# A change to a kernel

A Trainium2 kernel in raw Bass. Each change is traced through the code before it is run; then its result is given, and at the end why.

## The inputs

From the reference program:

~~~python
D_MODEL = 1024
BATCH = 1
SEQ = 512
DEPTH = 1
CHUNK = 64
RMS_EPS = 1e-6
SSD_HEADS = 16
SSD_HEAD_DIM = 64
SSD_INNER = SSD_HEADS * SSD_HEAD_DIM
SSD_GROUPS = 2
SSD_STATE = 128
CONV_K = 4
CONV_DIM = SSD_INNER + 2 * SSD_GROUPS * SSD_STATE
ATTN_HEADS = 16
ATTN_KV_HEADS = 4
ATTN_HEAD_DIM = 64
ATTN_WIDTH = ATTN_HEADS * ATTN_HEAD_DIM
KV_WIDTH = ATTN_KV_HEADS * ATTN_HEAD_DIM
WINDOW = 128
WINDOW_CHUNKS = WINDOW // CHUNK
BAND = WINDOW_CHUNKS * CHUNK
N_BRANCH = 2
IN_SPLITS = (SSD_INNER, CONV_DIM, SSD_HEADS, ATTN_WIDTH, KV_WIDTH, KV_WIDTH, N_BRANCH * D_MODEL)
IN_WIDTH = SSD_INNER + CONV_DIM + SSD_HEADS + ATTN_WIDTH + 2 * KV_WIDTH + N_BRANCH * D_MODEL
N_EXPERTS = 64
TOP_K = 6
N_ROUTE_GROUPS = 8
TOPK_GROUPS = 4
EXPERT_FF = 256
SHARED_FF = 256
ROUTE_SCALE = 2.5
kernel_name = "hybrid_ssd_swa_moe_adaln_block"
_drawn_inputs = setup_inputs
def setup_inputs(seed: int = 0) -> dict:
    key = jax.random.key(seed)
    ks = jax.random.split(key, 32)
    L, D = DEPTH, D_MODEL
    f32 = jnp.float32
    nrm = lambda k, shape, s: jax.random.normal(k, shape, f32) * s
    dt0 = jnp.exp(jax.random.uniform(ks[8], (L, SSD_HEADS), f32, np.log(1e-3), np.log(1e-1)))
    return {
        "x": nrm(ks[0], (BATCH, SEQ, D), 1.0),
        "c": nrm(ks[1], (BATCH, D), 1.0),
        "ada_w": nrm(ks[2], (L, D, 6 * D), 0.5 * D ** -0.5),
        "ada_b": nrm(ks[3], (L, 6 * D), 0.02),
        "norm1_g": 1.0 + nrm(ks[4], (L, D), 0.02),
        "w_in": nrm(ks[5], (L, D, IN_WIDTH), D ** -0.5),
        "conv_w": nrm(ks[6], (L, CONV_K, CONV_DIM), CONV_K ** -0.5),
        "conv_b": nrm(ks[7], (L, CONV_DIM), 0.02),
        "dt_bias": dt0 + jnp.log(-jnp.expm1(-dt0)),
        "a_log": jnp.log(jax.random.uniform(ks[9], (L, SSD_HEADS), f32, 1.0, 16.0)),
        "d_skip": 1.0 + nrm(ks[10], (L, SSD_HEADS), 0.1),
        "ssd_norm_g": 1.0 + nrm(ks[11], (L, SSD_INNER), 0.02),
        "attn_sinks": nrm(ks[12], (L, ATTN_HEADS), 0.5),
        "w_branch_ssd": nrm(ks[13], (L, SSD_INNER, D), SSD_INNER ** -0.5),
        "w_branch_attn": nrm(ks[14], (L, ATTN_WIDTH, D), ATTN_WIDTH ** -0.5),
        "w_out": nrm(ks[15], (L, D, D), D ** -0.5),
        "norm2_g": 1.0 + nrm(ks[16], (L, D), 0.02),
        "router_w": nrm(ks[17], (L, D, N_EXPERTS), D ** -0.5),
        "router_bias": nrm(ks[18], (L, N_EXPERTS), 0.01),
        "exp_w_gate": nrm(ks[19], (L, N_EXPERTS, D, EXPERT_FF), D ** -0.5),
        "exp_w_up": nrm(ks[20], (L, N_EXPERTS, D, EXPERT_FF), D ** -0.5),
        "exp_w_down": nrm(ks[21], (L, N_EXPERTS, EXPERT_FF, D), EXPERT_FF ** -0.5),
        "sh_w_gate": nrm(ks[22], (L, D, SHARED_FF), D ** -0.5),
        "sh_w_up": nrm(ks[23], (L, D, SHARED_FF), D ** -0.5),
        "sh_w_down": nrm(ks[24], (L, SHARED_FF, D), SHARED_FF ** -0.5),
        "final_g": 1.0 + nrm(ks[25], (D,), 0.02),
    }
def setup_inputs(seed=0):
    import zlib
    import numpy as np
    out = dict(_drawn_inputs(seed))
    spreads = {}
    factors = {'norm1_g': 3.068,
     'conv_b': 3.757,
     'ssd_norm_g': 10.93,
     'attn_sinks': 36.648,
     'final_g': 22.302,
     'd_skip': 34.236,
     'norm2_g': 3.753}
    for name, (base, spread) in spreads.items():
        noise = np.random.default_rng([zlib.crc32(name.encode()), seed]).standard_normal(out[name].shape)
        drawn = base * np.exp(spread * noise) if base else spread * noise
        out[name] = __import__('jax').numpy.asarray(drawn.astype(out[name].dtype))
    for name, factor in factors.items():
        out[name] = (out[name] * factor).astype(out[name].dtype)
    return out
~~~

## The kernel

This version passes the check below. Parts that the changes do not touch are left out, as marked.

~~~python
from contextlib import ExitStack
import concourse.bass as bass
from concourse import mybir
ALU = mybir.AluOpType
ACT = mybir.ActivationFunctionType
AX = mybir.AxisListType
F32 = mybir.dt.float32
U32 = mybir.dt.uint32
I32 = mybir.dt.int32
P = 128
SEQ = 512
D = 1024
T = SEQ // P
KC = D // P
# ... lines 15 to 20 left out
XBC = D + 2 * GROUPS * STATE
# ... lines 22 to 29 left out
OFF_XBC = D
# ... lines 31 to 39 left out
FF = 256
ROUTE_SCALE = 2.5
WB = 256
RING = 4
HALF = P // 2
SLOTS = 6
FIXED = 4
SINGLES = 20
PAIRED = SINGLES - FIXED
LAST = 6
SEQ0 = FIXED + 3 * PAIRED
KINDS = "FP" * FIXED + "SPSPSSP" * (PAIRED // 4)
BEFORE = len(KINDS)
NBLK = SEQ // HALF
NROW = SEQ * TOPK
NTAB = 2 * LAST + NROW // HALF + 2 * LAST
NONE = 65536.0
EMPTY = NBLK * NE
UNTIL_MERGED = 700
def plan():
    ranks = {"F": iter(range(FIXED)), "S": iter(range(FIXED, SINGLES)), "P": iter(range(SINGLES, SEQ0))}
    units = [[next(ranks[kind]) for _ in range(1 + (kind == "P"))] for kind in KINDS]
    used = [r for unit in units for r in unit] + list(range(SEQ0, NE))
    loads = list(range(FIXED)) + [r for r in used if r >= FIXED]
    slot, nth, refill = {}, {}, [[] for _ in units]
    for i, r in enumerate(loads):
        slot[r] = i if i < SLOTS else slot[used[i - SLOTS]]
        nth[r] = 1 + sum(slot[q] == slot[r] for q in loads[:i])
        if i >= SLOTS and r < SEQ0:
            refill[[used[i - SLOTS] in unit for unit in units].index(True)].append(r)
    return units, slot, nth, refill, loads[FIXED:SLOTS]
UNITS, SLOT, NTH, REFILL, FIRST = plan()
def hybrid_ssd_swa_moe_adaln_block(nc, a):
    w_in = a["w_in"][0].rearrange("(k p) c -> p k c", k=KC)
    w_ssd = a["w_branch_ssd"][0].rearrange("(p k) c -> p k c", k=KC)
    w_att = a["w_branch_attn"][0].rearrange("(k p) c -> p k c", k=KC)
    w_out = a["w_out"][0].rearrange("(k p) c -> p k c", k=KC)
    ada = a["ada_w"][0].rearrange("(p k) c -> p k c", k=KC)
    x_v = a["x"][0].rearrange("(t p) d -> p t d", p=P)
    blocks = [(w_in, OFF_XBC + WB * i) for i in range(XBC // WB)]
    blocks += [(w_in, OFF_Z + WB * i) for i in range(D // WB)]
    blocks += [(w_in, OFF_Q + WB * i) for i in range(D // WB)]
    blocks += [(w_in, OFF_K), (w_in, OFF_V)]
    blocks += [(w_ssd, WB * i) for i in range(D // WB)]
    for i in range(D // WB):
        blocks += [(w_in, OFF_G + WB * i), (w_in, OFF_G + D + WB * i), (w_att, WB * i)]
    blocks += [(w_out, WB * i) for i in range(D // WB)]
    BLK_Z = XBC // WB
    BLK_Q = BLK_Z + D // WB
    BLK_K = BLK_Q + D // WB
    BLK_V = BLK_K + 1
    BLK_S = BLK_V + 1
    BLK_M = BLK_S + D // WB
    BLK_OUT = BLK_M + 3 * (D // WB)
    JOB_XBC = 0
    JOB_Z = JOB_XBC + NXBC
    JOB_Q = JOB_Z + T * (D // WB)
    JOB_K = JOB_Q + PAIRS
    JOB_V = JOB_K + 2
    JOBS = JOB_V + T
    fills = iter(range(JOB_Q, JOBS))
    FILL = [[next(fills) for _ in range(2 if g in (0, 9) else 1)] for g in range(3 * T)]
    NVEC = 11
    NROWS = 5
# ... lines 104 to 109 stand in the diff
    w_up = a["exp_w_up"][0].rearrange("e (p k) f -> e p k f", k=KC)
    w_down = a["exp_w_down"][0].rearrange("e (p j) d -> e p j d", j=2)
    norm_d = nc.dram_tensor("norm_rows", [SEQ, D], F32, kind="Internal").ap()
    decay_d = nc.dram_tensor("decay_sums", [T, HEADS, P], F32, kind="Internal").ap()
    list_d = nc.dram_tensor("token_lists", [SEQ * NE, 4], F32, kind="Internal").ap()
    rows_d = nc.dram_tensor("expert_rows", [NROW, D], F32, kind="Internal").ap()
    out_v = a["out"][0].rearrange("(t p) d -> p t d", p=P)
    with ExitStack() as ctx:
        def tile(own, name, shape, dt=F32):
            return own.enter_context(nc.sbuf_tensor(name, shape, dt))
        def sem(name):
            return ctx.enter_context(nc.semaphore(name))
        h = tile(ctx, "h", [P, T, D])
        g2_row = tile(ctx, "g2_row", [P, D])
        mod2 = tile(ctx, "mod2", [P, 2, KC])
        ident = tile(ctx, "ident", [P, P])
        ones = tile(ctx, "ones", [P, P])
        tri = tile(ctx, "tri", [P, P])
        mhalf = tile(ctx, "mhalf", [P, 8])
        ps = ctx.enter_context(nc.psum_tensor("ps", [P, 8, BANK], F32))
        with ExitStack() as own:
            g1_row = tile(own, "g1_row", [P, D])
            work = tile(own, "work", [P, 3 * D])
            ring = tile(own, "ring", [P, RING, KC, WB])
            raw = tile(own, "raw", [P, NXBC, SEQ + TAPS - 1])
            n1T = tile(own, "n1T", [P, KC, SEQ])
            xbcT = tile(own, "xbcT", [P, NXBC, SEQ])
            siluz = tile(own, "siluz", [P, T, D])
            attT = tile(own, "attT", [P, PAIRS, SEQ])
            seg = tile(own, "seg", [P, HEADS, P])
            turned = tile(own, "turned", [P, PAIRS, P])
            btok = tile(own, "btok", [P, GROUPS * STATE])
            kdup = tile(own, "kdup", [P, KV, SEQ])
            v_even = tile(own, "v_even", [P, T, KV * HD])
            v_odd = tile(own, "v_odd", [P, T - 1, KV * HD])
            alibi = tile(own, "alibi", [P, PAIRS, P])
            state = tile(own, "state", [P, D])
            w_dt = tile(own, "w_dt", [P, KC, HEADS])
            vec = tile(own, "vec", [P, 64])
            cb = tile(own, "cb", [P, GROUPS, P])
            vrows = tile(own, "vrows", [5 * NXBC + 3 * KC, P])
            vcols = tile(own, "vcols", [P, 5 * NXBC + 3 * KC])
            small = tile(own, "small", [P, 144])
            dts = tile(own, "dts", [P, T, 2, HEADS])
            dtb = tile(own, "dtb", [HEADS, 4])
            sinks = tile(own, "sinks", [P, HEADS])
            sinkc = tile(own, "sinkc", [P, PAIRS])
            mx = tile(own, "mx", [P, 2, PAIRS])
            nmx = tile(own, "nmx", [P, 2, PAIRS])
            dsink = tile(own, "dsink", [P, 2, PAIRS])
            rsum = tile(own, "rsum", [P, 2, PAIRS])
            esink = tile(own, "esink", [P, 2, PAIRS])
            den = tile(own, "den", [P, 2, PAIRS])
            uss = tile(own, "uss", [P, GROUPS])
            urs = tile(own, "urs", [P, GROUPS])
        with ExitStack() as own:
            lists = tile(own, "lists", [P, NBLK * NE + 1, 4])
            gu_lo = tile(own, "gu_lo", [P, 2, 2, KC, FF])
            dn_lo = tile(own, "dn_lo", [P, 2, 2, D])
            gated = tile(own, "gated", [P, 2, FF])
            hid = tile(own, "hid", [P, FF])
            hidT = tile(own, "hidT", [P, 2, P])
            tie = tile(own, "tie", [HALF, NE])
            iota_q = tile(own, "iota_q", [HALF, NTAB])
# ... lines 174 to 229 left out
        def gu(s):
            return gu_lo[:, s - 2, :, :, :] if s in (2, 3) else gu_hi[:, s if s < 2 else s - 2, :, :, :]
# ... lines 232 to 237 left out
        n2T = gu(FIXED).rearrange("p a k f -> p (a k f)").rearrange("p (k t) -> p k t", k=KC)
        sh_gu, sh_dn = gu(FIXED + 1), dn(FIXED + 1)
# ... lines 240 to 250 left out
        blank = hn[:, T - 1, :]
        junk = gu(FIXED).rearrange("p a k f -> p (a k f)")
        fin_g = xsT[:, 0, :, :].rearrange("p k c -> p (k c)")
        widths = [KC * NE, NE, TOPK * NE, NE, RGROUPS * 8, RGROUPS * RGROUPS, RGROUPS * RGROUPS, P, RGROUPS * RGROUPS,
                  NE, NE, NE, T * RGROUPS, T * 8, T * 8, T * TOPK, T * TOPK, P, T, T * 4, T * TOPK * 4]
        routing = xsT[:, :, :, :].rearrange("p b k c -> p (b k c)")
        spans = [routing[:, sum(widths[:i]):sum(widths[:i + 1])] for i in range(len(widths))]
        r_w = spans[0].rearrange("p (k e) -> p k e", k=KC)
        r_b, biased = spans[1], spans[3]
        tmp = spans[2].rearrange("p (k e) -> p k e", k=TOPK)
        top2 = spans[4].rearrange("p (g w) -> p g w", w=8)
        cmp, eq = (spans[i].rearrange("p (g h) -> p g h", g=RGROUPS) for i in (5, 6))
        strict, iota_e = spans[7], spans[9]
        low = spans[8].rearrange("p (g h) -> p g h", g=RGROUPS)
        two_tiles, three_tiles = spans[10], spans[11]
        nth_of, place0 = spans[17], spans[18]
        entry0 = spans[19].rearrange("p (t w) -> p t w", t=T)
        parts0 = spans[20].rearrange("p (t w k) -> p t w k", t=T, w=4)
        gs, top8, indf, s6, p6 = (spans[i].rearrange("p (t w) -> p t w", t=T) for i in range(12, 17))
        w_slot = [sem(f"w_slot{i}") for i in range(RING)]
        x_in = [sem(f"x_in{t}") for t in range(T)]
        vec_in, rows_in, c_in = sem("vec_in"), sem("rows_in"), sem("c_in")
        early_in = [sem(f"early_in{i}") for i in range(KC)]
        late_in = [sem(f"late_in{i}") for i in range(4)]
        late_used = sem("late_used")
        const_step, const = sem("const_step"), sem("const")
        mean_done, root_done = sem("mean_done"), sem("root_done")
        squares, normed = sem("squares"), sem("normed")
        act_prep = sem("act_prep")
        early_done = sem("early_done")
        mod_ready, mod_done = sem("mod_ready"), sem("mod_done")
        xT_ready, n1_done = sem("xT_ready"), sem("n1_done")
        dve_step = sem("dve_step")
        dt_ready, proj_ready = sem("dt_ready"), sem("proj_ready")
        proj_read = [sem(f"proj_read{i}") for i in range(2)]
        raw_done, conv_done, xbc_done = sem("raw_done"), sem("conv_done"), sem("xbc_done")
        dt_biased, dt_act = sem("dt_biased"), sem("dt_act")
        dtT_done, dtok_ready, dtok_done = sem("dtT_done"), sem("dtok_ready"), sem("dtok_done")
        tok_ready, xtok_done, btok_done = sem("tok_ready"), sem("xtok_done"), sem("btok_done")
        ex_in, ex_done = sem("ex_in"), sem("ex_done")
        xdt_done, xdec_done, skip_done = sem("xdt_done"), sem("xdec_done"), sem("skip_done")
        summed_ready, summed_done, summed_out = sem("summed_ready"), sem("summed_done"), sem("summed_out")
        decay_in, seg_done, decay_done, m_done = sem("decay_in"), sem("seg_done"), sem("decay_done"), sem("m_done")
        y_ready, y_read, state_done = sem("y_ready"), sem("y_read"), sem("state_done")
        usq_in, usq_done, u_done = sem("usq_in"), sem("usq_done"), sem("u_done")
        uT_ready, uT_done = sem("uT_ready"), sem("uT_done")
        s_ready, s_read, nmx_done, exp_done = sem("s_ready"), sem("s_read"), sem("nmx_done"), sem("exp_done")
        prob_done, pT_ready, pT_done = sem("prob_done"), sem("pT_ready"), sem("pT_done")
        att_ready, att_done = sem("att_ready"), sem("att_done")
        late_ready, late_read = sem("late_ready"), sem("late_read")
        b_ready, b_done = sem("b_ready"), sem("b_done")
        g_ready, g_sig, g_ssd, g_read, merged_done = sem("g_ready"), sem("g_sig"), sem("g_ssd"), sem("g_read"), sem("merged_done")
        o_ready, o_read = sem("o_ready"), sem("o_read")
        rconst_step, rconst = sem("c2_step"), sem("c2")
        small_in, shared_in, fin_in = sem("small_in"), sem("shared_in"), sem("fin_in")
        rows_counted = sem("rows_counted")
        h_done, hn_done, hn_out = sem("h_done"), sem("hn_done"), sem("hn_out")
        hT_ready, n2_act, n2_dve = sem("hT_ready"), sem("n2_act"), sem("n2_dve")
        logt_ready, score_done = sem("logt_ready"), sem("score_done")
        routed, counted, ordered = sem("routed"), sem("counted"), sem("ordered")
        PLACE, OVER, MARK = range(T + 1, T + 4)
        ORDER, TABLE = range(T + 1, T + 3)
        blank_out, listed, lists_in, lists_rest = sem("blank_out"), sem("listed"), sem("lists_in"), sem("lists_rest")
        sgu_ready, sgate_done, shid_done, sht_ready, shT_done, sy_ready, sy_read = (
            sem("sgu_ready"), sem("sgate_done"), sem("shid_done"), sem("sht_ready"), sem("shT_done"), sem("sy_ready"),
# ... lines 316 to 321 stand in the diff
        scattered = [sem(f"scattered{b}") for b in range(2)]
        exT_ready, exT_act, exT_dve = sem("exT_ready"), sem("exT_act"), sem("exT_dve")
        gu_ready, gate_done, hid_done = sem("gu_ready"), sem("gate_done"), sem("hid_done")
        ht_ready, hT_done, ey_ready, ey_dve = sem("ht_ready"), sem("hidT_done"), sem("ey_ready"), sem("ey_dve")
        tail_sum, fsq_in, fin_done, stored = sem("tail_sum"), sem("fsq_in"), sem("fin_done"), sem("stored")
        block = ctx.enter_context(nc.Block())
        def block_used(n):
            if n < BLK_Z:
                return proj_ready, JOB_XBC + 2 * (n + 1)
            if n < BLK_Q:
                return proj_ready, JOB_Z + T * (n - BLK_Z + 1)
            if n < BLK_V:
                return proj_ready, JOB_Q + 2 * (n - BLK_Q + 1)
            if n < BLK_S:
                return proj_ready, JOBS
            if n < BLK_M:
                return b_ready, 2 * (n - BLK_S + 1)
            if n < BLK_OUT:
                return g_ready, 2 * (n - BLK_M + 1)
            return o_ready, T * (D // WB)
        def two_rows(t, part):
# ... lines 343 to 348 stand in the diff
        def load_turns(eng):
            eng.wait_ge(ordered, TABLE)
            return eng.value_load(turns_i[0:1, 0:1], min_val=0, max_val=4) + 1
        @block.sync
        def _(sp):
            def load_block(n):
                w, col = blocks[n]
                if n >= RING:
                    sp.wait_ge(*block_used(n - RING))
                sp.dma_start(ring[:, n % RING, :, :], w[:, :, col:col + WB]).then_inc(w_slot[n % RING], 16)
            def load_rows(part):
                ks = PARTS[part]
                for n in range(OUTER // 2):
                    w, col = blocks[n]
                    sp.dma_start(ring[:, n, ks, :], w[:, ks, col:col + WB]).then_inc(w_slot[part], 16)
            def load_chunk(k):
                for half in range(2):
                    sp.dma_start(early[k][:, :, half, :], ada[:, :, D * half + P * k:D * half + P * k + P])\
                        .then_inc(early_in[k], 16)
            load_chunk(0)
            for t in range(T):
                sp.dma_start(xn[:, t, :], x_v[:, t, :]).then_inc(x_in[t], 16)
            load_rows(0)
            load_chunk(1)
            load_rows(1)
            load_chunk(2)
            load_rows(2)
            for k in range(3, KC):
                load_chunk(k)
            load_block(OUTER // 2)
            sp.dma_start(w_dt[:, :, :], w_in[:, :, OFF_DT:OFF_DT + HEADS]).then_inc(vec_in, 16)
            for dst, src in [
                (dtb[:, 0:1], a["dt_bias"][0].rearrange("(h o) -> h o", o=1)),
                (dtb[:, 1:2], a["a_log"][0].rearrange("(h o) -> h o", o=1)),
                (ab[0], a["ada_b"][0, 3 * D:4 * D].rearrange("(p k) -> p k", k=KC)),
                (ab[1], a["ada_b"][0, 4 * D:5 * D].rearrange("(p k) -> p k", k=KC)),
                (gssd, a["ssd_norm_g"][0].rearrange("(p k) -> p k", k=KC)),
                (n2g, a["norm2_g"][0].rearrange("(p k) -> p k", k=KC)),
                (dskip, a["d_skip"][0:1, :].broadcast_to([P, HEADS])),
                (sinks[:, :], a["attn_sinks"][0:1, :].broadcast_to([P, HEADS])),
            ]:
                sp.dma_start(dst, src).then_inc(vec_in, 16)
            sp.dma_start(g1_row[:, :], a["ada_b"][0:1, 2 * D:3 * D].broadcast_to([P, D])).then_inc(vec_in, 16)
            sp.dma_start(g2_row[:, :], a["ada_b"][0:1, 5 * D:6 * D].broadcast_to([P, D])).then_inc(vec_in, 16)
            for n in range(RING, len(blocks)):
                load_block(n)
            sp.wait_ge(merged_done, KC)
            sp.dma_start(r_w[:, :, :], a["router_w"][0].rearrange("(p k) e -> p k e", k=KC)).then_inc(small_in, 16)
            sp.dma_start(r_b, a["router_bias"][0:1, :].broadcast_to([P, NE])).then_inc(small_in, 16)
            sp.dma_start(sh_gu[:, 0, :, :], a["sh_w_gate"][0].rearrange("(p k) f -> p k f", k=KC)).then_inc(shared_in, 16)
            sp.dma_start(sh_gu[:, 1, :, :], a["sh_w_up"][0].rearrange("(p k) f -> p k f", k=KC)).then_inc(shared_in, 16)
            sp.dma_start(sh_dn, a["sh_w_down"][0].rearrange("(p j) d -> p j d", j=2)).then_inc(shared_in, 16)
# ... lines 401 to 408 stand in the diff
                if e == FIXED // 2:
                    sp.wait_ge(o_ready, T * (D // WB))
                load_gu(e, e)
                load_dn(e, e)
            sp.wait_ge(ordered, ORDER)
            def expert(r):
                return sp.value_load(order[0:1, r:r + 1], min_val=0, max_val=NE - 1)
            ids = [expert(r) for r in FIRST]
            sp.wait_ge(sgu_ready, T)
            sp.wait_ge(gathered[0], 16)
            load_gu(FIXED, ids[0])
            load_dn(FIXED, ids[0])
            load_gu(FIXED + 1, ids[1])
            sp.wait_ge(sy_ready, T)
            load_dn(FIXED + 1, ids[1])
            downs = []
            for un in range(BEFORE):
                ids = [expert(r) for r in REFILL[un]]
                if ids:
                    sp.wait_ge(gu_ready, un + 1)
                    for r, e in zip(REFILL[un], ids):
                        load_gu(SLOT[r], e)
                if downs:
                    sp.wait_ge(ey_ready, un)
                    for r, e in downs:
                        load_dn(SLOT[r], e)
                downs = list(zip(REFILL[un], ids))
            count = load_turns(sp)
            with sp.Fori(0, count) as j:
                for m in range(LAST):
                    ids = [sp.value_load(table[0:1, bass.ds(j * (2 * LAST) + (2 * m + i), 1)], min_val=0,
                                         max_val=EMPTY) & (NE - 1) for i in range(2)]
                    slots = [SLOT[SEQ0 + 2 * m + i] for i in range(2)]
                    for i in range(2):
                        sp.to_reg(ids[i])
                    sp.wait_ge(gu_ready, j * LAST + (BEFORE - SLOTS // 2 + m + 1))
                    for i in range(2):
                        load_gu(slots[i], ids[i])
                    sp.wait_ge(ey_ready, j * LAST + (BEFORE - SLOTS // 2 + m + 1))
                    for i in range(2):
                        load_dn(slots[i], ids[i])
            units, each = count * LAST + BEFORE, count * (16 * LAST // 2) + 16 * BEFORE // 2
            sp.to_reg(units), sp.to_reg(each)
            sp.wait_ge(exT_act, units + 1)
            sp.wait_ge(exT_dve, units + 1)
            sp.dma_start(fin_g, a["final_g"].rearrange("(o d) -> o d", o=1).broadcast_to([P, D])).then_inc(fin_in, 16)
            for b in range(2):
                sp.wait_ge(scattered[b], each)
            sp.wait_ge(ey_ready, units)
            rows_v = rows_d.rearrange("(t p k) d -> p t (k d)", p=P, k=TOPK)
            for t in range(T):
                for part in range(3):
                    sp.dma_start(two_rows(t, part), rows_v[:, t, 2 * D * part:2 * D * part + 2 * D]).then_inc(rows_in_part(t, part)[0], 16)
            for t in range(T):
                sp.wait_ge(fin_done, t + 1)
                sp.dma_start(out_v[:, t, :], h[:, t, :]).then_inc(stored, 16)
            sp.wait_ge(stored, 16 * T)
        @block.gpsimd
        def _(pool):
            pool.memset(ident[:, :], 0.0).then_inc(const_step, 1)
            pool.memset(ones[:, :], 1.0).then_inc(const_step, 1)
            pool.memset(tri[:, :], 1.0).then_inc(const_step, 1)
            pool.memset(raw[:, :, 0:TAPS - 1], 0.0).then_inc(const_step, 1)
            pool.memset(mhalf[:, :], -0.5).then_inc(const, 1)
            pool.wait_ge(const_step, 4)
# ... lines 474 to 482 left out
            for half in range(2):
                rows = slice(64 * half, 64 * half + 64)
# ... lines 485 to 497 left out
            for half in range(2):
                rows = slice(64 * half, 64 * half + 64)
# ... lines 500 to 558 left out
            def list_tile(t, ks=range(TOPK)):
                pool.wait_ge(blank_out, 16)
                pool.wait_ge(ordered, t + 1)
                for k in ks:
# ... lines 563 to 580 left out
            pool.iota(bound[:, :], [[2 * LAST, 4]], base=2 * LAST, channel_multiplier=0,
# ... lines 582 to 588 left out
            def lower(un):
                r = UNITS[un][0]
                return r if r < FIXED else pool.value_load(order[0:1, r:r + 1], min_val=0, max_val=NE - 1)
            def from_table(j, m):
                return pool.value_load(table[0:1, bass.ds(j * (2 * LAST) + 2 * m, 1)], min_val=0, max_val=EMPTY)
# ... lines 594 to 639 left out
            with pool.Fori(0, count) as j:
                for m in range(LAST):
                    done = j * LAST + (BEFORE + m)
# ... lines 643 to 649 left out
            units, each = count * LAST + BEFORE, count * (16 * LAST // 2) + (16 * BEFORE // 2 + 16)
# ... lines 651 to 658 left out
        def _(act):
# ... lines 660 to 671 left out
            for t in range(T):
                act.wait_ge(x_in[t], 16)
                act.activation((xdt, xdec, skip, state[:, :])[t], xn[:, t, :], ACT.Square, accum_out=sq[:, t:t + 1]).then_inc(squares, 1)
            for k in range(KC):
                act.wait_ge(mod_done, k + 1)
                act.wait_ge(xT_ready, k + 1)
                act.activation(n1T[:, k, :], ps[:, OUTER, :], ACT.Identity, bias=B1[:, k:k + 1],
                               scale=A1[:, k:k + 1]).then_inc(n1_done, 1)
            act.wait_ge(vec_in, 16 * NVEC)
            for half in range(2):
                to = slice(64 * half, 64 * half + 64)
# ... lines 683 to 687 left out
            def raw_copy(j):
                act.wait_ge(proj_ready, JOB_XBC + j + 1)
                act.activation(raw[:, j, TAPS - 1:], ps[:, j if j < OUTER else j % 2, :], ACT.Copy).then_inc(raw_done, 1)
            for j in range(OUTER + 2):
# ... lines 692 to 694 left out
                if j == OUTER:
# ... lines 696 to 699 left out
            for j in range(OUTER + 2, NXBC):
                raw_copy(j)
            for i in range(D // WB):
                for t in range(T):
# ... lines 704 to 707 left out
                    if i == 0 or t < 2 and i == 1:
                        conv_silu(OUTER + T * i + t)
# ... lines 710 to 758 left out
            for c in range(NCH):
# ... lines 760 to 764 left out
                keys = slice(0, CHUNK if c == 0 else P)
# ... lines 766 to 772 left out
            for i in range(D // WB):
# ... lines 774 to 779 left out
                if i == 1:
                    act.wait_ge(late_used, NLATE)
                    act.dma_start(h[:, :, :], x_v).then_inc(x_in[0], 16)
# ... lines 783 to 834 left out
            with act.Fori(0, count) as j:
                for m in range(LAST):
                    at = j * LAST + (BEFORE + m)
# ... lines 838 to 844 left out
        def _(dve):
# ... lines 846 to 853 left out
            def modulation_sum(k):
                acc = early_acc[k % 2]
                dve.wait_ge(early_in[k], 32)
                for kk in range(KC):
                    part = early[k][:, kk, :, :].rearrange("p s c -> p (s c)")
                    if kk == 0:
                        chain(dve.tensor_scalar(acc, part, silc[:, 0:1], None, ALU.mult))
                    else:
                        ins = dve.scalar_tensor_tensor(out=acc, in0=part, scalar=silc[:, kk:kk + 1], in1=acc,
# ... lines 863 to 897 left out
            for j in range(OUTER):
# ... lines 899 to 902 left out
            dve.tensor_scalar(dtw[0], ps[0:HEADS, OUTER, :], dtb[:, 0:1], None, ALU.add).then_inc(dt_biased, 1)
# ... lines 904 to 916 left out
            for j in range(OUTER, NXBC):
# ... lines 918 to 1021 left out
            def late_out(n):
# ... lines 1023 to 1026 left out
                for half in range(2):
                    bank, cols = ps[:, 3 + 4 * half, :], slice(BANK * half, BANK * half + BANK)
# ... lines 1029 to 1062 left out
            dve.wait_ge(x_in[0], 32)
            def residual(t, half):
                cols = slice(BANK * half, BANK * half + BANK)
# ... lines 1066 to 1204 left out
            def upper_column(un):
                r = UNITS[un][-1]
# ... lines 1207 to 1209 left out
                return e + NE if len(UNITS[un]) == 1 else e
            def from_table(j, m):
                return dve.value_load(table[0:1, bass.ds(j * (2 * LAST) + (2 * m + 1), 1)], min_val=0, max_val=EMPTY)
# ... lines 1213 to 1225 left out
            chain(dve.tensor_scalar(first[:, :], ps[0:HALF, 7, 2 * NE:2 * NE + NBLK + 1], float(2 * LAST), None, ALU.add))
# ... lines 1227 to 1255 left out
            with dve.Fori(0, count) as j:
                for m in range(LAST):
                    at = j * LAST + (BEFORE + m)
                    hidden(m % 2, m % 6, at + 1)
                    turn_in((m + 1) % 2, at + 2)
                    dve.wait_ge(scattered[(m - 1) % 2], j * (16 * LAST // 2) + 16 * ((BEFORE + m - 1) // 2))
                    rows_out((m - 1) % 2, at)
                    upper((m + 3) % 6, from_table(j, m + 3))
            units = count * LAST + BEFORE
            dve.wait_ge(scattered[1], count * (16 * LAST // 2) + 16 * (BEFORE // 2 - 1))
# ... lines 1266 to 1284 left out
        def _(pe):
            def block_in(n):
                pe.wait_ge(w_slot[n % RING], 16 * (n // RING + (1 if n % RING == RING - 1 else OUTER // 2)))
                return ring[:, n % RING, :, :]
            def bank_for(n):
                pe.wait_ge(*((raw_done, n - OUTER + 1) if n < OUTER + 2 else bank_read(n - 2)))
# ... lines 1291 to 1295 left out
            def features(n, w, lo, ks=range(KC)):
                bank = bank_for(n)
                for k in ks:
# ... lines 1299 to 1301 left out
            def tokens(n, w, t, ks=range(KC)):
                bank = bank_for(n)
                for k in ks:
# ... lines 1305 to 1312 left out
            def next_tile(k):
# ... lines 1314 to 1318 left out
                for t in range(T):
                    pe.wait_ge(normed, t + 1)
                    ins = pe.transpose(ps[:, OUTER, P * t:P * t + P], xn[:, t, P * k:P * k + P], ident[:, :])
                ins.then_inc(xT_ready, 1)
            first_rows = {ks.start: part for part, ks in enumerate(PARTS)}
            next_tile(0)
            for k in range(KC):
                pe.wait_ge(n1_done, k + 1)
                for j in range(OUTER):
                    if j == OUTER // 2 and k < KC - 1:
                        next_tile(k + 1)
                    w = ring[:, j // 2, :, :]
                    if j == 0 and k in first_rows:
                        pe.wait_ge(w_slot[first_rows[k]], 16 * OUTER // 2)
# ... lines 1333 to 1337 left out
            for k in range(KC):
                ins = pe.matmul(ps[0:HEADS, OUTER, :], w_dt[:, k, :], n1T[:, k, :], start=(k == 0), stop=(k == KC - 1))
            ins.then_inc(dt_ready, 1)
            for j in range(OUTER, NXBC):
# ... lines 1342 to 1359 left out
            def fill(n, ks=range(KC)):
                if n < JOB_K:
                    m = n - JOB_Q
                    features(n, block_in(BLK_Q + m // 2), P * (m % 2), ks)
                elif n < JOB_V:
                    features(n, block_in(BLK_K), P * (n - JOB_K), ks)
                else:
                    tokens(n, block_in(BLK_V), n - JOB_V, ks)
            def turn_tile(t):
                rows = slice(P * t, P * t + P)
# ... lines 1370 to 1385 left out
            def outputs(t):
                rows = slice(P * t, P * t + P)
# ... lines 1388 to 1416 left out
            for t in range(T):
# ... lines 1418 to 1423 left out
                *front, last = FILL[3 * t + 2]
                for n in front:
                    fill(n)
                fill(last, range(KC // 2))
                turn_u(t)
                fill(last, range(KC // 2, KC))
            def qk(c):
# ... lines 1431 to 1439 left out
                for j in range(PAIRS):
                    for half in range(2):
                        rows = slice(64 * half, 64 * half + 64)
# ... lines 1443 to 1470 left out
            def ssd_branch(m, ks):
# ... lines 1472 to 1474 left out
                for k in ks:
# ... lines 1476 to 1546 left out
                    pe.wait_ge(ordered, t)
                ahead = (None, sel[:, 0, :], two_tiles, three_tiles)[t]
                if t >= 1:
                    pe.matmul(ps[:, 6, NE * t:NE * t + NE], ones[:, :], ahead, start=True, stop=False)
                pe.matmul(ps[:, 6, NE * t:NE * t + NE], strict, sel[:, t, :], start=(t == 0), stop=True)\
                    .then_inc(counted, 1)
            for t in range(T):
                out_rows(t, 0)
                out_rows(t, 1)
                if t >= 1:
                    turn_h(t - 1)
                out_rows(t, 2)
                if t >= 2:
                    positions(t - 2)
                if t >= 1:
                    router(t - 1)
                out_rows(t, 3)
            def shared_gu(t, ks=range(KC)):
                pe.wait_ge(shared_in, 48)
                if t == 2:
                    pe.wait_ge(n2_dve, T)
                if t == 3:
                    pe.wait_ge(ordered, T)
                for k in ks:
                    ins = pe.matmul(ps[:, SH_BANK[t], :], n2T[:, k, P * t:P * t + P], sh_gu[:, :, k, :],
                                    start=(k == 0), stop=(k == KC - 1))
                if k == KC - 1:
                    ins.then_inc(sgu_ready, 1)
            def shared_turn(t):
                pe.wait_ge(shid_done, t + 1)
                if t == 0:
                    pe.wait_ge(n2_act, T)
                else:
                    pe.wait_ge(shT_done, t)
                for j in range(2):
                    ins = pe.transpose(ps[:, 4, P * j:P * j + P], sh_hid[:, t, :].rearrange("p (f j) -> p j f", j=2)[:, j, :],
                                       ident[:, :])
                ins.then_inc(sht_ready, 1)
            def shared_down(t):
                pe.wait_ge(shT_done, t + 1)
                if t == 0:
                    pe.wait_ge(o_read, 2 * T)
                    pe.wait_ge(upper_done, 2)
                elif t == 1:
                    pe.wait_ge(shid_done, T)
                else:
                    pe.wait_ge(sy_read, t - 1)
                for j in range(2):
                    for half in range(2):
                        ins = pe.matmul(ps[:, (2, 5)[t % 2] + half, :], sh_hidT[:, t % 2, j, :],
                                        sh_dn[:, j, BANK * half:BANK * half + BANK], start=(j == 0), stop=(j == 1))
                ins.then_inc(sy_ready, 1)
            def list_of_first():
                pe.wait_ge(list0_in, 1)
                pe.wait_ge(o_read, 2 * T)
                for t in range(T):
                    ins = pe.matmul(ps[:, 3, 0:4], taken[:, t, :], entry0[:, t, :], start=(t == 0), stop=(t == T - 1))
                ins.then_inc(list0_ready, 1)
            def turn_in(b, landed):
                pe.wait_ge(gathered[b], landed)
                for k in range(KC):
                    ins = pe.transpose(ps[:, k // 4, P * (k % 4):P * (k % 4) + P],
                                       xs[:, b, :].rearrange("p (f k) -> p k f", k=KC)[:, k, :], ident[:, :])
                ins.then_inc(exT_ready, 1)
# ... lines 1611 to 1618 stand in the diff
                ins.then_inc(gu_ready, 1)
            def down(slots):
                for jj in range(2):
                    for half in range(2):
                        for rows, s in parts(slots):
                            ins = pe.matmul(ps[rows, 5 + half, :], hidT[:, jj, rows],
                                            dn(s)[:, jj, BANK * half:BANK * half + BANK], start=(jj == 0), stop=(jj == 1))
                ins.then_inc(ey_ready, 1)
            def hidden_T(ready):
                pe.wait_ge(hid_done, ready)
                for jj in range(2):
                    ins = pe.transpose(ps[:, 4, P * jj:P * jj + P], hid[:, :].rearrange("p (f j) -> p j f", j=2)[:, jj, :],
                                       ident[:, :])
                ins.then_inc(ht_ready, 1)
            shared_gu(0)
            turn_h(T - 1)
            positions(T - 2)
            shared_gu(1, range(2))
            router(T - 1)
            shared_gu(1, range(2, KC))
            shared_gu(2, range(1))
            positions(T - 1)
            pe.wait_ge(score_done, T)
            for i, tokens_in in enumerate((three_tiles, sel[:, T - 1, :])):
                ins = pe.matmul(ps[:, 7, 0:NE], ones[:, :], tokens_in, start=(i == 0), stop=(i == 1))
            ins.then_inc(rows_counted, 1)
            shared_gu(2, range(1, 6))
            list_of_first()
            shared_gu(2, range(6, KC))
            shared_turn(0)
            pe.wait_ge(routed, PLACE)
            pe.matmul(ps[0:1, 7, NE:2 * NE], ecol[:, 0:1], place, start=True, stop=True).then_inc(counted, 1)
            shared_gu(3)
            pe.wait_ge(shid_done, 2)
            turn_in(0, 16)
            pe.wait_ge(routed, OVER)
            sums_over = ps[0:HALF, 7, 2 * NE:2 * NE + NBLK + 1]
            pe.matmul(sums_over, strict[0:HALF, 0:HALF], excess[:, :], start=True, stop=False)
            for b in range(1, NBLK + 1):
                ins = pe.matmul(sums_over[:, b:], ones[0:HALF, 0:HALF], excess[:, b - 1:b].broadcast_to([HALF, NBLK + 1 - b]),
                                start=False, stop=(b == NBLK))
            ins.then_inc(counted, 1)
            shared_turn(1)
            shared_down(0)
            shared_turn(2)
            shared_down(1)
            shared_turn(3)
            pe.wait_ge(routed, MARK)
            for b in range(NBLK):
                ins = pe.matmul(ps[0:1, 7, 3 * NE:3 * NE + NTAB], ecol[:, b:b + 1], mark[:, b, :],
                                start=(b == 0), stop=(b == NBLK - 1))
            ins.then_inc(counted, 1)
            shared_down(2)
            shared_down(3)
            pe.wait_ge(sy_read, 3)
            for un in range(BEFORE):
                for r in UNITS[un]:
                    pe.wait_ge(gu_in[SLOT[r]], 32 * NTH[r])
                pe.wait_ge(exT_act, un + 1)
# ... lines 1678 to 1684 stand in the diff
                    if un >= 2:
                        pe.wait_ge(ey_dve, un - 1)
                    else:
                        pe.wait_ge(sy_read, T)
                    for r in UNITS[un - 1]:
                        pe.wait_ge(dn_in[SLOT[r]], 16 * NTH[r])
                    down([SLOT[r] for r in UNITS[un - 1]])
                hidden_T(un + 1)
            pairs = [[SEQ0 + 2 * m + i for i in range(2)] for m in range(LAST)]
            previous = [UNITS[BEFORE - 1]] + pairs[:LAST - 1]
            count = load_turns(pe)
            with pe.Fori(0, count) as j:
                for m in range(LAST):
                    at = j * LAST + (BEFORE + m)
                    for r in pairs[m]:
                        pe.wait_ge(gu_in[SLOT[r]], j * (32 * 2 * LAST // SLOTS) + 32 * NTH[r])
# ... lines 1701 to 1707 stand in the diff
                    for r in previous[m]:
                        pe.wait_ge(dn_in[SLOT[r]], j * (16 * 2 * LAST // SLOTS) + 16 * NTH[r])
                    down([SLOT[r] for r in previous[m]])
                    hidden_T(at + 1)
            units = count * LAST + BEFORE
            pe.wait_ge(hT_done, units)
            pe.wait_ge(ey_dve, units - 1)
            for r in pairs[LAST - 1]:
                pe.wait_ge(dn_in[SLOT[r]], count * (16 * 2 * LAST // SLOTS) + 16 * (NTH[r] - 2 * LAST // SLOTS))
            down([SLOT[r] for r in pairs[LAST - 1]])
            pe.to_reg(units)
            pe.wait_ge(exT_act, units + 1)
            pe.wait_ge(exT_dve, units + 1)
            pe.wait_ge(ey_dve, units)
            for t in range(T):
                for part in range(2):
                    pe.wait_ge(*rows_in_part(t, part))
                    for k in range(2):
                        for half in range(2):
                            ins = pe.matmul(ps[:, 2 * t + half, :], ident[:, :],
                                            two_rows(t, part)[:, D * k + BANK * half:D * k + BANK * half + BANK],
                                            start=(part == 0 and k == 0), stop=(part == 1 and k == 1))
                ins.then_inc(tail_sum, 1)
INPUTS = ["x", "c", "ada_w", "ada_b", "norm1_g", "w_in", "conv_w", "conv_b", "dt_bias", "a_log", "d_skip",
          "ssd_norm_g", "attn_sinks", "w_branch_ssd", "w_branch_attn", "w_out", "norm2_g", "router_w",
          "router_bias", "exp_w_gate", "exp_w_up", "exp_w_down", "sh_w_gate", "sh_w_up", "sh_w_down", "final_g"]
def kernel(**inputs):
    import numpy as np
    import concourse.bacc as bacc
    from concourse.bass_utils import run_bass_kernel_spmd
    nc = bacc.Bacc("TRN2", target_bir_lowering=False, num_devices=1)
    arrays, a = {}, {}
    for name in INPUTS:
        array = np.ascontiguousarray(inputs[name])
        arrays[f"in_{name}_dram"] = array
        a[name] = nc.dram_tensor(f"in_{name}_dram", array.shape, mybir.dt.from_np(array.dtype), kind="ExternalInput").ap()
    a["out"] = nc.dram_tensor("out_0_dram", (1, SEQ, D), F32, kind="ExternalOutput").ap()
    hybrid_ssd_swa_moe_adaln_block(nc, a)
    r = run_bass_kernel_spmd(nc, [arrays], core_ids=[0])
    return r.results[0]["out_0_dram"]
~~~

## The check

Each version is built for the chip and then run in the instruction-level simulator with its race detector on. The run must end, and the outputs must be finite and agree with the reference within bounds. A version can fail by a data race, a semaphore race, a deadlock, NaN or inf, wrong values, a read of memory that it has not written, or a refusal by the build. The simulator fills memory that was never written with NaN and refuses most reads of bytes that still belong to an earlier tile.

## Change 1, to the kernel above

~~~diff
--- before.py
+++ after.py
@@ -104,6 +104,7 @@
     OUTER = 6
     PARTS = [slice(0, 1), slice(1, 3), slice(3, KC)]
     NLATE = 4 * KC
+    HALVES = (slice(0, KC // 2), slice(KC // 2, KC))
     LATE_ORDER = (1, 2, 0, 3)
     LATE_AT = ((0, 2), (1, 0), (1, 2), (2, 0))
     w_gate = a["exp_w_gate"][0].rearrange("e (p k) f -> e p k f", k=KC)
@@ -316,6 +317,7 @@
             sem("sy_read"))
         list0_in, list0_ready = sem("list0_in"), sem("list0_ready")
         gu_in = [sem(f"gu_in{s}") for s in range(SLOTS)]
+        gu_rest = w_slot + [sem(f"gu_rest{s}") for s in range(RING, SLOTS)]
         dn_in = [sem(f"dn_in{s}") for s in range(SLOTS)]
         meta_done, upper_done = sem("meta_done"), sem("upper_done")
         gathered = [sem(f"gathered{b}") for b in range(2)]
@@ -343,6 +345,10 @@
             return flat(dn(t)) if part == 2 else gu(t)[:, part, :, :].rearrange("p k f -> p (k f)")
         def rows_in_part(t, part):
             return (x_in[t], 48 if t == 0 else 32) if part == 2 else (early_in[2 * t + part], 48)
+        def rest_in(s, loads):
+            last = len(blocks) - 1 - (len(blocks) - 1 - s) % RING
+            ring_used = 16 * (last // RING + (1 if s == RING - 1 else OUTER // 2)) if s < RING else 0
+            return gu_rest[s], loads + ring_used
         def entry(half, v):
             rows = slice(HALF * half, HALF * half + HALF)
             return lists[rows, v, :] if isinstance(v, int) else lists[rows, bass.ds(v, 1), :].rearrange("p o w -> p (o w)")
@@ -401,8 +407,9 @@
             def which(src, e):
                 return src[e] if isinstance(e, int) else src[bass.ds(e, 1)].rearrange("o p k f -> (o p) k f")
             def load_gu(s, e):
-                sp.dma_start(gu(s)[:, 0, :, :], which(w_gate, e)).then_inc(gu_in[s], 16)
-                sp.dma_start(gu(s)[:, 1, :, :], which(w_up, e)).then_inc(gu_in[s], 16)
+                for ks, landed in zip(HALVES, (gu_in[s], gu_rest[s])):
+                    sp.dma_start(gu(s)[:, 0, ks, :], which(w_gate, e)[:, ks, :]).then_inc(landed, 16)
+                    sp.dma_start(gu(s)[:, 1, ks, :], which(w_up, e)[:, ks, :]).then_inc(landed, 16)
             def load_dn(s, e):
                 sp.dma_start(dn(s)[:, :, :], which(w_down, e)).then_inc(dn_in[s], 16)
             for e in range(FIXED):
@@ -1611,8 +1618,11 @@
             def parts(slots):
                 return [(slice(0, P), slots[0])] if len(slots) == 1 else \
                     [(slice(HALF * i, HALF * i + HALF), s) for i, s in enumerate(slots)]
-            def gate_up(b, slots):
+            def gate_up(b, slots, loads):
                 for k in range(KC):
+                    if k == KC // 2:
+                        for s, seen in zip(slots, loads):
+                            pe.wait_ge(*rest_in(s, seen))
                     for rows, s in parts(slots):
                         ins = pe.matmul(ps[rows, 2 + b, :], xsT[:, b, k, rows], gu(s)[:, :, k, :],
                                         start=(k == 0), stop=(k == KC - 1))
@@ -1678,7 +1688,7 @@
                 pe.wait_ge(exT_dve, un + 1)
                 if un >= 2:
                     pe.wait_ge(hid_done, un - 1)
-                gate_up(un % 2, [SLOT[r] for r in UNITS[un]])
+                gate_up(un % 2, [SLOT[r] for r in UNITS[un]], [32 * NTH[r] for r in UNITS[un]])
                 turn_in((un + 1) % 2, 16 * ((un + 1) // 2 + 1))
                 if un >= 1:
                     pe.wait_ge(hT_done, un)
@@ -1701,7 +1711,8 @@
                     pe.wait_ge(exT_act, at + 1)
                     pe.wait_ge(exT_dve, at + 1)
                     pe.wait_ge(hid_done, at - 1)
-                    gate_up(m % 2, [SLOT[r] for r in pairs[m]])
+                    gate_up(m % 2, [SLOT[r] for r in pairs[m]],
+                            [j * (32 * 2 * LAST // SLOTS) + 32 * NTH[r] for r in pairs[m]])
                     turn_in((m + 1) % 2, j * (16 * LAST // 2) + 16 * ((BEFORE + m + 1) // 2 + 1))
                     pe.wait_ge(hT_done, at)
                     pe.wait_ge(ey_dve, at - 1)
~~~

### Trace

1. The hunks, in order.
   - Hunk 1 adds `HALVES`: k 0..3 and k 4..7.
   - Hunk 2 adds `gu_rest`: the four `w_slot` semaphores, reused, plus new `gu_rest4` and `gu_rest5`.
   - Hunk 3 adds `rest_in(s, loads)`, which offsets the wait by the ring's old total for s < 4.
   - Hunk 4 splits `load_gu` into four DMAs; first halves count on `gu_in[s]`, second halves on `gu_rest[s]`.
   - Hunk 5 gives `gate_up` a wait on `rest_in` at k = 4.
   - Hunks 6 and 7 pass the load totals from the unrolled units and from the `Fori` loop.

2. Is the offset the ring's true total? `XBC` = 1024 + 512 = 1536, so the blocks number 6 + 4 + 4 + 2 + 4 + 12 + 4 = 36.
   - For s = 0, `last` = 35 - (35 - 0) % 4 = 32, and 32 // 4 = 8. The offset is 16 * (8 + 3) = 176. The code increments `w_slot[0]` three times in `load_rows(0)` and once each for blocks 4, 8, ..., 32, which is 8 more: 11 * 16 = 176.
   - Slots 1 and 2 likewise give 176 (blocks 33 and 34 last).
   - For s = 3, block 3 by `load_block(OUTER // 2)`, then blocks 7..35: 9 * 16 = 144, and the formula gives 16 * (8 + 1) = 144. The totals agree.

3. Are the load counts right? `gu_in[s]` still gets 2 * 16 = 32 per load, as does `gu_rest[s]`. Thus `32 * NTH[r]` fits both. In the loop each slot is refilled 2 * 6 / 6 = 2 times per trip, which is the j * 64 term. Trip 0 waits for 32 * NTH, trip 1 for 64 more. For s = 4, 5 the offset is 0 and the semaphore is new. The counts are consistent.

4. Can a refill overwrite a second half still to be read, or increment `gu_rest[s]` before PE's earlier wait? The unrolled refill follows `sp.wait_ge(gu_ready, un + 1)`, and `gu_ready` is incremented by the last matmul, k = 7, after the k = 4 wait. The loop's refill waits for `BEFORE - SLOTS // 2 + m + 1` units in the same way. Each refill is ordered after the use of its slot's previous load.

5. Can the new wait deadlock? For units 0..3 the second halves are issued on SP straight after the first halves, with no wait inside `load_gu`. PE stopping at k = 4 needs only DMAs already issued. Transposes by `turn_in` come later on PE, as before. Nothing in the new wait feeds back to those DMAs.

6. Are the operands legal? Destination `gu(s)[:, 0, ks, :]` is 128 partitions x 4 x 256; the source has been cut to `[:, ks, :]` after `which`, with the same shape and k contiguous per partition. The runtime expert index enters through `bass.ds` as before. Destinations of the halves are disjoint: k 0..3 and k 4..7. PE reads k < 4 after `gu_in`, k >= 4 after `gu_rest`. No byte is read before its own half's wait.

7. Now the shared semaphores: when does the first expert load increment `w_slot[0]`, relative to the ring's last wait on it? On SP the order is:
   - `for n in range(RING, len(blocks)): load_block(n)`, ending with blocks 32..35 (`w_out`).
   - `sp.wait_ge(merged_done, KC)`.
   - Five small and shared loads with no wait.
   - `for e in range(FIXED)`: e = 0 and e = 1 run `load_gu(e, e)`; only at e = 2 comes `sp.wait_ge(o_ready, T * (D // WB))`.

   Diff lines 401 to 408 run up to the `for` line, so no wait is hidden there.

8. Slots for e = 0, 1: `plan()` puts `loads` 0..3 in slots 0..3, and the call passes `load_gu(e, e)`. Thus `gu_rest[0]` is `w_slot[0]` and `gu_rest[1]` is `w_slot[1]`. Each gets +32 before SP has waited for `o_ready`.

9. PE's waits on those: `block_in(32)` waits `w_slot[0] >= 16 * (8 + 3)` = 176, and `block_in(33)` waits `w_slot[1] >= 176`, for the output blocks whose use increments `o_ready`. Before block 32 lands, `w_slot[0]` holds 160. Block 32 brings it to 176; the gate's second half of expert 0 brings +16 and the up's +16.

10. Does anything force block 32 to have landed before expert 0's second half starts? Block 32 is issued after `block_used(28)`, which is `g_ready >= 18`. `merged_done >= 8` depends on the merge of blocks 20..31, not on `w_out`. No SP wait between names `w_slot`, or `o_ready`. Both DMAs may therefore be in flight together.

11. Could the SP queue close it? The Trainium skill's DMA page says completion is not FIFO per issuing engine, and that two DMAs in flight sharing a semaphore can let a wait pass early, since one DMA's engine increments fill the other's missing count. So 160 + 16 from the gate's second half, or a mixture, can meet the wait of 176 while block 32 is incomplete. The elapsed time makes that unlikely, but no semaphore excludes it.

12. What of slots 2 and 3? Those loads follow `o_ready >= 16`, hence every use of blocks 34 and 35, hence their landing. They are closed. For slots 0 and 1 the later `rest_in` wait of 176 + 32 needs all increments and is unambiguous in itself; the ambiguous wait is the older one in `block_in`.

13. Other places: the lines that call `block_in` for `w_out` are left out, but the definition and `block_used`'s `o_ready` for these blocks show that PE takes them through the ring. Two more semaphores alter no memory space. The final rows written over `gu(t)` follow `ey_ready >= units`, after all `rest_in` waits.

14. Weighing: counts, data halves and refill order hold. The remaining fault is expert 0's and 1's increments on `w_slot[0]` and `w_slot[1]`, not ordered after PE's waits for 176. A semaphore race is the forecast; wrong data from a half-landed `w_out` block would be only its rare consequence.

Verdict before the run: it fails with a semaphore race (chance of passing: 17 in 100).

### Result

The version failed with a semaphore race.

~~~text
SemaphoreRace: SP (I-165) increments semaphore 100:w_slot0 from 176 to 192 and is not ordered after PE (I-8664)'s wait for it >= 176, which can be met by SP (I-150) (incremented it to 176) and also by this update: on hardware the wait may pass after either.
~~~

## Trying a fix

Step 10 found this: SP I-165 takes `w_slot0` from 176 to 192, unordered after PE I-8664's wait for 176. SP must see each slot's ring total before that expert's load; being ordered after the counted increments suffices, and `w_slot[1]` needs it equally.

~~~diff
--- before.py
+++ after.py
@@ -416,4 +416,5 @@
                 if e == FIXED // 2:
                     sp.wait_ge(o_ready, T * (D // WB))
+                sp.wait_ge(*rest_in(e, 0))
                 load_gu(e, e)
                 load_dn(e, e)
~~~

With loads 0, `rest_in` gives 176 for slots 0 to 2 and 144 for slot 3, so each expert increment follows every increment that the ring's last wait counts. All those DMAs are already issued, so SP cannot deadlock; experts 2 and 3 get a redundant wait. No semaphore or space is added. The remaining risk is a second fault in left-out lines, though counts and refill order hold. Chance of passing: 90 in 100.

The patched version passed the check.

The pass confirms that SP's own wait for the ring totals orders the later increments, with no fault hidden behind it. It cures the race in slots 0 and 1; the patched version was not run on a chip. It gives up some overlap: the first halves of experts 0 and 1, which count on `gu_in`, now also wait for `w_out` blocks 32 and 33. The waits for slots 2 and 3 were not tested alone.

## Why change 1 failed

The rule is on the Trainium skill's DMA page: DMAs in flight together that share a semaphore can meet a wait between them. Before the change nothing incremented `w_slot` after its last ring block, so the last wait on each slot was safe; the earlier ones rest on the wait for `block_used` in `load_block`. On a chip PE could read a half-landed `w_out` block; the DMA page reports stale reads from this sharing. That was not run here.

The trace in hindsight. Steps 7 to 11 decided it, and they hold but for one case in step 11. Block 32 and the gate's second half both span 128 partitions and run from SP on the same 16 engines, and each engine's increment lands after its earlier writes. Thus all 16 increments of the gate's second half cannot arrive while block 32 is incomplete; it is the mixture that can meet the wait of 176 early. Recounted: 36 blocks; 3 + 8 = 11 increments, 176; slot 3 has 9, 144; `block_used(28)` gives `g_ready` 2 * 9 = 18. Step 10's account of `merged_done` and step 12's closing of slots 2 and 3 rest partly on left-out lines; the message does not test slots 1 to 3. The patched version waits for the ring total of each of the four slots before its first expert load, so the doubt about them goes too.

To carry over. When a change reuses a DMA semaphore for new loads, check that the first new increment is ordered after every older wait on it has passed, or after all the increments that those waits count, not only that the new wait's total is right.
